# A change to a kernel

A Trainium2 kernel in raw Bass. Each change is traced through the code before it is run; then its result is given, and at the end why.

## The inputs

From the reference program:

~~~python
D_MODEL = 1024
BATCH = 1
SEQ = 1024
DEPTH = 1
MEM_LEN = 256
HEAD_DIM = 64
EPS = 1e-6
N_LRU_HEADS = 6
D_LRU = N_LRU_HEADS * HEAD_DIM
CONV_WIDTH = 4
LRU_C = 8.0
N_SWA_HEADS = 6
N_SWA_KV = 2
SWA_GROUP = N_SWA_HEADS // N_SWA_KV
D_SWA = N_SWA_HEADS * HEAD_DIM
D_SWA_KV = N_SWA_KV * HEAD_DIM
WINDOW = 128
BLOCK = 128
N_MEM_HEADS = 4
D_MEM = N_MEM_HEADS * HEAD_DIM
D_MIX = D_LRU + D_SWA + D_MEM
D_IN = 2 * D_LRU + D_SWA + 2 * D_SWA_KV + D_MEM
N_EXPERTS = 32
TOP_K = 4
D_FF = D_MODEL
SWIGLU_ALPHA = 1.702
SWIGLU_LIMIT = 7.0
MOE_BLOCK = 128
kernel_name = "hymba_style_rglru_swa_sink_mem_moe"
_drawn_inputs = setup_inputs
def setup_inputs(seed: int = 0) -> dict:
    key = jax.random.key(seed)
    ks = jax.random.split(key, 32)
    f32 = jnp.float32
    L = DEPTH
    def nrm(k, shape, scale):
        return jax.random.normal(k, shape, f32) * scale
    def gain(k, shape):
        return 1.0 + 0.05 * jax.random.normal(k, shape, f32)
    u = jax.random.uniform(ks[8], (L, D_LRU), f32, 0.9, 0.999)
    a0 = u ** (1.0 / LRU_C)
    lam = jnp.log(a0) - jnp.log1p(-a0)
    return {
        "x": jax.random.normal(ks[0], (BATCH, SEQ, D_MODEL), f32),
        "mem": jax.random.normal(ks[1], (BATCH, MEM_LEN, D_MODEL), f32),
        "g_mix": gain(ks[2], (L, D_MODEL)),
        "w_in": nrm(ks[3], (L, D_MODEL, D_IN), D_MODEL ** -0.5),
        "conv_w": nrm(ks[4], (L, CONV_WIDTH, D_LRU), CONV_WIDTH ** -0.5),
        "conv_b": nrm(ks[5], (L, D_LRU), 0.02),
        "lru_wa": nrm(ks[6], (L, N_LRU_HEADS, HEAD_DIM, HEAD_DIM), HEAD_DIM ** -0.5),
        "lru_ba": nrm(ks[7], (L, D_LRU), 0.02),
        "lru_wx": nrm(ks[9], (L, N_LRU_HEADS, HEAD_DIM, HEAD_DIM), HEAD_DIM ** -0.5),
        "lru_bx": nrm(ks[10], (L, D_LRU), 0.02),
        "lru_lambda": lam,
        "q_norm_swa": gain(ks[11], (L, HEAD_DIM)),
        "k_norm_swa": gain(ks[12], (L, HEAD_DIM)),
        "swa_sinks": nrm(ks[13], (L, N_SWA_HEADS), 0.5),
        "g_mem": gain(ks[14], (L, D_MODEL)),
        "w_mem_kv": nrm(ks[15], (L, D_MODEL, 2 * D_MEM), D_MODEL ** -0.5),
        "q_norm_mem": gain(ks[16], (L, HEAD_DIM)),
        "k_norm_mem": gain(ks[17], (L, HEAD_DIM)),
        "g_out_lru": gain(ks[18], (L, D_LRU)),
        "g_out_swa": gain(ks[19], (L, D_SWA)),
        "g_out_mem": gain(ks[20], (L, D_MEM)),
        "w_out": nrm(ks[21], (L, D_MIX, D_MODEL), D_MIX ** -0.5),
        "g_ffn": gain(ks[22], (L, D_MODEL)),
        "w_router": nrm(ks[23], (L, D_MODEL, N_EXPERTS), D_MODEL ** -0.5),
        "b_router": nrm(ks[24], (L, N_EXPERTS), 0.01),
        "w1": nrm(ks[25], (L, N_EXPERTS, D_MODEL, 2 * D_FF), D_MODEL ** -0.5),
        "b1": nrm(ks[26], (L, N_EXPERTS, 2 * D_FF), 0.02),
        "w2": nrm(ks[27], (L, N_EXPERTS, D_FF, D_MODEL), D_FF ** -0.5),
        "b2": nrm(ks[28], (L, N_EXPERTS, D_MODEL), 0.02),
    }
def setup_inputs(seed=0):
    import zlib
    import numpy as np
    out = dict(_drawn_inputs(seed))
    spreads = {}
    factors = {'lru_ba': 6.807, 'lru_bx': 3.945, 'swa_sinks': 6.046, 'b1': 6.773, 'b2': 7.801}
    for name, (base, spread) in spreads.items():
        noise = np.random.default_rng([zlib.crc32(name.encode()), seed]).standard_normal(out[name].shape)
        drawn = base * np.exp(spread * noise) if base else spread * noise
        out[name] = __import__('jax').numpy.asarray(drawn.astype(out[name].dtype))
    for name, factor in factors.items():
        out[name] = (out[name] * factor).astype(out[name].dtype)
    return out
~~~

## The kernel

This version passes the check below. Parts that the changes do not touch are left out, as marked.

~~~python
from contextlib import ExitStack
import concourse.bass as bass
from concourse import mybir
F32 = mybir.dt.float32
F32R = mybir.dt.float32r
F16 = mybir.dt.float16
BF16 = mybir.dt.bfloat16
I32 = mybir.dt.int32
U32 = mybir.dt.uint32
ALU = mybir.AluOpType
ACT = mybir.ActivationFunctionType
AX_X = mybir.AxisListType.X
P = 128
D = 1024
S = 1024
NT = S // P
KD = D // P
MEM = 256
DH = 64
NQ = 6
NM = 4
DL = 384
LT = DL // P
E = 32
TOPK = 4
FF = 1024
HALF = 512
EPS = 1e-6
LIMIT = 7.0
ALPHA = 1.702
PASS = 2 * P
MAXPART = S // PASS
NPASS = 50
XW = D + E
SLOT = 2048
NSLOT = 12
NPART = 2 * NSLOT
RAW = 6
SPLIT = 8
LEAD = 6
WHOLE = (8, 10)
AHEAD_OOB = 1 << 20
LRU, GATE, Q, K, V, QM = 0, 3, 6, 9, 10, 11
NCT = 13
C_GMIX, C_GMEM, C_CONVW, C_CONVB, C_BA, C_BX, C_LAM, C_QS, C_KS, C_QM, C_KM, C_GOL, C_GOS, C_GOM = (
    0, 8, 16, 28, 31, 34, 37, 40, 41, 42, 43, 44, 47, 50)
NCOL = 52
C_EPS, C_SP8, C_NSP8 = 52, 53, 56
NVEC = 10 + 8
NPOOLC = 11
NRT = 3
def hymba_layer(nc, x, mem, g_mix, w_in, conv_w, conv_b, lru_wa, lru_ba, lru_wx, lru_bx, lru_lambda,
# ... lines 53 to 55 left out
    with ExitStack() as ctx:
        def sb(name, shape, dt=F32):
            return ctx.enter_context(nc.sbuf_tensor(name, shape, dt))
        def sem(name):
            return ctx.enter_context(nc.semaphore(name))
        ring = sb("ring", [P, RAW * SLOT])
        km = sb("km", [P, 2, MEM])
        vm = sb("vm", [P, 2, MEM])
        ident = sb("ident", [P, P])
        st = sb("st", [P, 128])
        maskb = sb("maskb", [P, NT, E], BF16)
        top8 = sb("top8", [P, NT, 8])
        idx8 = sb("idx8", [P, NT, 8], U32)
        idxf = sb("idxf", [P, NT, 8])
        iota_e = sb("iota_e", [P, E])
        iota_p = sb("iota_p", [P, 1])
        tri = sb("tri", [P, P], BF16)
        onesb = sb("onesb", [P, P], BF16)
        tokid = sb("tokid", [P, NT], F16)
        cnt = sb("cnt", [P, E])
        npass = sb("npass", [P, E])
        cum = sb("cum", [P, E])
        ptab = sb("ptab", [P, 3])
        TE, TPART, TTWO, TDBL, TALL = 0, P, 2 * P, 3 * P, 4 * P
        ttab = sb("ttab", [1, 4 * P + 1], I32)
        dblrow = sb("dblrow", [1, 2 * P])
        credit = sb("credit", [P, 16])
        idx_next = sb("idx_next", [P, 2], I32)
        idx_cur = sb("idx_cur", [P, 2], I32)
        no_index = sb("no_index", [P, 2], I32)
        pad = sb("pad", [P, 2])
        gate_cur = sb("gate_cur", [P, 2])
        early = ExitStack()
        def sb_early(name, shape, dt=F32):
            return early.enter_context(nc.sbuf_tensor(name, shape, dt))
        work = sb_early("work", [P, 14336])
        uT = sb_early("uT", [P, NCT, S])
        xh = sb_early("xh", [P, NT, D])
        wB = ring[:, 0:6144].rearrange("p (k c) -> p k c", k=KD)
        wV = ring[:, 6144:7168].rearrange("p (k c) -> p k c", k=KD)
        mem_sb = ring[:, 7168:9216].rearrange("p (t d) -> p t d", t=2)
        sqtmp = ring[:, 9216:11264].rearrange("p (i t) -> p i t", i=2)
        band = ring[:, 11264:11776].rearrange("p (i k) -> p i k", i=2)
        wA = [work[:, 3072 * i:3072 * (i + 1)].rearrange("p (k c) -> p k c", k=KD) for i in range(2)]
        xnT = work[:, 6144:14336].rearrange("p (k t) -> p k t", k=KD)
        w_out_sb = work[:, 6144:14336].rearrange("p (k c) -> p k c", k=KD)
        lru_tmp = work[:, 0:6144].rearrange("p (i t) -> p i t", i=6)
        scores_sb = ring[:, 0:4608].rearrange("p (b h k) -> p b h k", b=3, h=NQ)
        probsT = ring[:, 4608:6144].rearrange("p (j q) -> p j q", j=12)
        o_sb = ring[:, 6144:6912].rearrange("p (b c) -> p b c", b=2)
        o_sq = ring[:, 11776:12160]
        xs = uT[:, 5:9, :]
        w_mem = uT[:, 9:13, :].rearrange("p a b -> p (a b)").rearrange("p (k c) -> p k c", k=KD)
        ms = uT[:, 3:5, :]
        sqscr = uT[:, 0, :]
        memT_v = uT[:, 1:3, :].rearrange("p a b -> p (a b)").rearrange("p (k t) -> p k t", k=KD)
        kz = [[lru_tmp[:, 1, :], lru_tmp[:, 0, :]], [ring[:, 8192:9216], lru_tmp[:, 2, :]]]
# ... lines 113 to 115 left out
        NH = 14
# ... lines 117 to 125 left out
        def col(i, n=1):
            return vecs[:, i:i + n]
# ... lines 128 to 159 left out
        ps = ctx.enter_context(nc.psum_tensor("ps", [P, 8, HALF], F32))
# ... lines 161 to 184 left out
        sc_done, sc_out, nmx_ready, exp_done, sink_in, sink_exp = map(
            sem, "sc_done sc_out nmx_ready exp_done sink_in sink_exp".split())
        pt_done, pt_act, pt_dve, pv_done, o_ready, o_ss, yt_done, yt_out = map(
            sem, "pt_done pt_act pt_dve pv_done o_ready o_ss yt_done yt_out".split())
        grp_ms, grp_root, grp_rs = sem("grp_ms"), sem("grp_root"), sem("grp_rs")
        op_done, op_out, h_sq, h_ms, h_root, xr_ready = map(
            sem, "op_done op_out h_sq h_ms h_root xr_ready".split())
        xt_done, xt_out, lg_done, lg_out = map(sem, "xt_done xt_out lg_done lg_out".split())
        ex_in, ex_done, mask_ready, pos_done, gates_ready, gt_done, gt_out, init_mm, init_ready = map(
            sem, "ex_in ex_done mask_ready pos_done gates_ready gt_done gt_out init_mm init_ready".split())
        ptab_ready, ttab_ps, ttab_ready = sem("ptab_ready"), sem("ttab_ps"), sem("ttab_ready")
        slot_in = [sem(f"slot_in{i}") for i in range(RAW)]
        hi_ready = sem("hi_ready")
        raw_done = [sem(f"raw_done{i}") for i in range(RAW)]
        w_used, y_half = sem("w_used"), sem("y_half")
        b1_in, b1_zero, b1_plus, b1_hi, b1_lo, sel_ready, b1_turned = map(
            sem, "b1_in b1_zero b1_plus b1_hi b1_lo sel_ready b1_turned".split())
        onehot_ready, ids_done, idx_ready, idxcur_ready, gate_copied = map(
            sem, "onehot_ready ids_done idx_ready idxcur_ready gate_copied".split())
        xg_in = sem("xg_in")
        (scattered, h_free, gel_ready, act_ready, at_done,
         ahi_ready, alo_ready, combined, xgt_done, xhi_ready, xlo_ready) = (
            [sem(f"{n}{g}") for g in range(2)] for n in
            ("scattered h_free gel_ready act_ready at_done "
             "ahi_ready alo_ready combined xgt_done xhi_ready xlo_ready").split())
        vec_ps, vec_ready, lam_in, lam_exp, gw_in, rroot_ready, spread, lru_gained, kz_zero, padded = map(
            sem, "vec_ps vec_ready lam_in lam_exp gw_in rroot_ready spread lru_gained kz_zero padded".split())
        zeroed, moe_step = sem("zeroed"), sem("moe_step")
        units = [(h, LRU + c) for h in range(2) for c in range(LT)]
        units += [(h, c) for c in (K, Q, Q + 1, Q + 2, QM, QM + 1, GATE, GATE + 1, GATE + 2, V) for h in range(2)]
        upos = {u: i for i, u in enumerate(units)}
        def unit_bank(i):
            return i % 4 if units[i][1] != V else 6 + units[i][0]
        normt = [(uT[:, K, :], S, C_KS), (km[:, :, :].rearrange("p a b -> p (a b)"), 2 * MEM, C_KM)]
        normt += [(uT[:, Q + i, :], S, C_QS) for i in range(3)] + [(uT[:, QM + i, :], S, C_QM) for i in range(2)]
        norm_units = [(0, 0), (1, 0)] + [(h, n) for h in range(2) for n, (_, w, _) in enumerate(normt) if n and h < w // HALF]
        items = [(kind, b) for b in range(NT) for kind in ("swa", "mem")]
        def heads(kind):
            return NQ if kind == "swa" else NM
        def score_banks(kind):
            return [(h, h + 1) for h in range(0, heads(kind), 2)]
        scb, hc, ytc = [0], [0], [0]
        for kind, _ in items:
            scb.append(scb[-1] + len(score_banks(kind)))
            hc.append(hc[-1] + heads(kind))
            ytc.append(ytc[-1] + heads(kind) // 2)
        ptac = [0]
        for kind, _ in items:
            ptac.append(ptac[-1] + (heads(kind) // 2 + 1) // 2)
        def whole_of(groups):
            return WHOLE if len(groups) == 1 else ()
        def next_x_bank(groups):
            return 5 if len(groups) == 1 else 4
        def ids_bank(groups):
            return 3 if len(groups) == 1 else 6
        def y_bank(groups, g, b):
            return 6 - 4 * b + g if len(groups) == 2 else 1 + 3 * b
        def counted(h, whole):
            return 3 if h % 2 == 0 and h // 2 - 1 in whole else 1
        def part(h):
            return ring[:, (h // 2 % RAW) * SLOT + (h % 2) * (SLOT // 2):(h // 2 % RAW) * SLOT + (h % 2 + 1) * (SLOT // 2)].rearrange(
                "p (k c) -> p k c", k=2)
        def pairs_apart(a):
            return a.rearrange("p k (c two) -> p k two c", two=2)
        def halves_of(a):
            return a.rearrange("p k (two c) -> p k two c", two=2)
        def slot(s):
            return ring[:, (s % RAW) * SLOT:(s % RAW + 1) * SLOT].rearrange("p (k c) -> p k c", k=4)
# ... lines 253 to 259 left out
        def load_vectors(eng, which):
            for base, k, at, n, src in vector_rows[which::2]:
                eng.dma_start(vrow[base:base + k, at:at + n], src).then_inc(vec_in, 16)
# ... lines 263 to 271 left out
            def load_wA(i):
                sp.dma_start(wA[i], wv[:, :, i * DL:(i + 1) * DL]).then_inc(wA_in[i], 16)
# ... lines 274 to 293 left out
            def load_slot(e, s):
                if s < 8:
                    src = w1v[bass.ds(e, 1), :, 4 * (s % 2):4 * (s % 2) + 4, HALF * (s // 2):HALF * (s // 2) + HALF]
                else:
                    src = w2v[bass.ds(e, 1), :, 2 * (s - 8):2 * (s - 8) + 2, :]
                dst = slot(s) if s < 8 else slot(s).rearrange("p (k b) c -> p k (b c)", k=2)
                sp.dma_start(dst, src.rearrange("o p k c -> (o p) k c")).then_inc(slot_in[s % RAW], 16)
# ... lines 301 to 328 left out
        def _(po):
# ... lines 330 to 372 left out
            for t in (kz[0][0], kz[0][1], kz[1][1]):
                po.memset(t, 0.0).then_inc(kz_zero, 1)
            for c in range(LT):
                u = uT[:, LRU + c, :]
                po.wait_ge(ylru, c + 1)
                po.tensor_tensor(lru_tmp[:, 3 + c, :], u, u, ALU.mult).then_inc(lru_sq, 1)
                po.wait_ge(lru_sq, c + 1)
                po.tensor_scalar(u, u, col(C_GOL + c), None, ALU.mult).then_inc(lru_gained, 1)
            for i in range(NT):
                po.wait_ge(xr_ready, i + 1)
                po.dma_start(xrows[i * P:(i + 1) * P, 0:D], xrow[i % 2]).then_inc(xrow_out[i % 2], 16)
            for i in range(2):
                po.wait_ge(xrow_out[i], 16 * NT // 2)
            po.wait_ge(op_done, 6 * NT)
            po.wait_ge(xt_done, 2 * NT)
            po.memset(gatesT, 0.0).then_inc(padded, 1)
            po.memset(b2_sb, 0.0).then_inc(padded, 1)
            po.memset(b1_raw, 0.0).then_inc(b1_zero, 1)
            po.memset(xg[:, :, :], 0.0).then_inc(zeroed, 1)
            po.iota(iota_s[:, :], [[1, S + PASS]], base=0, channel_multiplier=0,
                    allow_small_or_imprecise_dtypes=True).then_inc(zeroed, 1)
            po.wait_ge(lg_done, NT)
            po.memset(limit[:, 0, :], LIMIT).then_inc(zeroed, 1)
            po.memset(limit[:, 1, :], LIMIT + 1.0).then_inc(zeroed, 1)
            po.wait_ge(gates_ready, 1)
            po.dma_start(xrows.rearrange("(t p) c -> p t c", p=P)[:, :, D:XW], gates[:, :, :]).then_inc(gates_out, 16)
            po.wait_ge(gates_out, 16)
            none_reg, last_row = po.alloc_register("none"), po.alloc_register("last_row")
            po.reg_mov(none_reg, 0)
            def by_index(idx, g):
                return bass.IndirectOffsetOnAxis(ap=idx[:, g:g + 1], axis=0)
            def gather_x():
                po.wait_ge(zeroed, 2)
                for g in range(2):
                    po.reg_add(last_row, none_reg, S - 1)
                    po.indirect_dma_start(out=xg[:, g, :], out_offset=None, in_=xrows[:, :],
                                          in_offset=by_index(idx_next, g),
                                          bounds_check=last_row, oob_is_err=False).then_inc(xg_in, 16)
            po.wait_ge(idx_ready, 1)
            gather_x()
            for s in range(LEAD):
                po.wait_ge(hi_ready, s + 1)
                po.tensor_tensor(halves_of(w_lo[s][:, :, :]), pairs_apart(part(s)), halves_of(w_hi[s][:, :, :].bitcast(F32)),
                                 ALU.subtract).then_inc(raw_done[s // 2], 1)
            po.wait_ge(init_out, 16 * NT)
            po.memset(no_index[:, :], 0).then_inc(zeroed, 1)
            po.wait_ge(zeroed, 5)
            total = po.value_load(ttab[0:1, TALL:TALL + 1], min_val=1, max_val=NPASS)
            with po.Fori(0, total) as p:
                two = po.value_load(ttab[0:1, bass.ds(p + TTWO, 1)], min_val=0, max_val=1)
                dbl = po.value_load(ttab[0:1, bass.ds(p + TDBL, 1)], min_val=0, max_val=NPASS)
                before = (p, dbl)
                def body(groups):
                    po.tensor_tensor(idx_cur[:, :], idx_next[:, :], no_index[:, :], ALU.add).then_inc(idxcur_ready, 1)
                    po.wait_ge(idx_ready, p + 2)
                    for g in groups:
                        po.wait_ge(xgt_done[g], before[g] + 1)
                    po.wait_ge(gate_copied, p + 1)
                    gather_x()
                    po.wait_ge(idxcur_ready, p + 1)
                    for g in groups:
                        po.wait_ge(combined[g], before[g] * 2 + 4)
                        po.reg_add(last_row, none_reg, S - 1)
                        po.indirect_dma_start(out=out[0], out_offset=by_index(idx_cur, g), in_=y[:, g, :],
                                              in_offset=None, bounds_check=last_row, oob_is_err=False,
                                              compute_op=ALU.add).then_inc(scattered[g], 16)
                    for g in groups:
                        po.wait_ge(scattered[g], before[g] * 16 + 16)
                with po.If(two > 0):
                    body((0, 1))
                with po.Else():
                    body((0,))
            po.wait_ge(xg_in, total * 32 + 32)
        @block.scalar
        def _(act_e):
            load_vectors(act_e, 1)
            def root_of_mean(n):
                a, b = ((0, 2), (2, 6), (6, 10))[n]
                act_e.wait_ge(ms_ready, n + 1)
                act_e.activation(st[:, 32 + a:32 + b], st[:, 16 + a:16 + b], ACT.Sqrt).then_inc(rt_ready, 1)
            act_e.wait_ge(mem_in, 16)
            for t in range(2):
                if t:
                    act_e.wait_ge(sq_sum, 1)
                act_e.activation(sqscr, mem_sb[:, t, :], ACT.Square, accum_out=st[:, t:t + 1]).then_inc(sq_sum, 1)
            root_of_mean(0)
            act_e.wait_ge(lam_in, 1)
            act_e.activation(lamt[:, 1, :], lamt[:, 1, :], ACT.Exp).then_inc(lam_exp, 1)
            for h in range(2):
                act_e.wait_ge(x_in[h], 16)
                for t in range(4):
                    i = 4 * h + t
                    act_e.wait_ge(sq_sum, i + 2)
                    act_e.activation(sqscr, xh[:, i, :], ACT.Square,
                                     accum_out=st[:, 2 + i:3 + i]).then_inc(sq_sum, 1)
# ... lines 468 to 472 left out
            def take_unit(i):
                h, c = units[i]
                act_e.wait_ge(in_done, i + 1)
                if i == 0:
                    act_e.wait_ge(sq_sum, 10)
                act_e.activation(uT[:, c, h * HALF:(h + 1) * HALF], ps[:, unit_bank(i), :], ACT.Copy).then_inc(in_out, 1)
# ... lines 479 to 491 left out
            def norm_square(n):
                t, w, g = normt[n]
                if n == 1:
                    act_e.wait_ge(mkv_out, 4)
                else:
                    act_e.wait_ge(in_out, upos[(1, (K, None, Q, Q + 1, Q + 2, QM, QM + 1)[n])] + 1)
                if n >= 2:
                    act_e.wait_ge(nss, n - 1)
                act_e.activation(sqtmp[:, n % 2, 0:w], t, ACT.Square).then_inc(nsq, 1)
# ... lines 501 to 542 left out
            def take_probs(j):
                kind, b = items[j]
                for k in range(0, heads(kind) // 2, 2):
                    act_e.wait_ge(pt_done, ytc[j] + k + 1)
                    if j:
                        act_e.wait_ge(pv_done, j)
                    act_e.activation(probsT[:, 4 * k:4 * k + 4, :], ps[:, 4, :].rearrange("p (a b) -> p a b", a=4),
                                     ACT.Copy).then_inc(pt_act, 1)
            def take_o(j):
                kind, b = items[j]
                w = heads(kind) * DH
                act_e.wait_ge(o_ready, j + 1)
                if j:
                    act_e.wait_ge(o_ss, j)
                act_e.activation(o_sq[:, 0:w], o_sb[:, j % 2, 0:w], ACT.Square,
                                 accum_out=st[:, 96 + j:97 + j]).then_inc(o_ss, 1)
# ... lines 559 to 590 left out
            def take_xhi(n, g, bank):
                act_e.wait_ge(xgt_done[g], n)
                act_e.activation(xT_hi[g][:, :, :], ps[:, bank:bank + 2, :].rearrange("p m (a b) -> p (m a) b", a=4),
                                 ACT.Copy).then_inc(xhi_ready[g], 1)
# ... lines 595 to 606 left out
            act_e.wait_ge(lg_done, NT)
            act_e.activation(b1w[:, :].rearrange("p (j two c) -> p j two c", j=4, two=2),
                             b1_raw.rearrange("p (j c two) -> p j two c", j=4, two=2), ACT.Copy).then_inc(b1_hi, 1)
            act_e.wait_ge(init_out, 16 * NT)
            total = act_e.value_load(ttab[0:1, TALL:TALL + 1], min_val=1, max_val=NPASS)
            with act_e.Fori(0, total) as p:
                two = act_e.value_load(ttab[0:1, bass.ds(p + TTWO, 1)], min_val=0, max_val=1)
                dbl = act_e.value_load(ttab[0:1, bass.ds(p + TDBL, 1)], min_val=0, max_val=NPASS)
                p24 = act_e.snap(p * NPART)
                p32 = act_e.snap(p * 32)
                pieces = (act_e.snap(p * 4), act_e.snap(dbl * 4))
                def body(groups):
                    whole = whole_of(groups)
                    def split_hi(s):
                        if s in whole:
                            return
                        act_e.wait_ge(slot_in[s % RAW], p32 + 16 * (s // RAW + 1))
                        for h in (2 * s, 2 * s + 1):
                            act_e.wait_ge(w_used, p24 + (h + 1 - (SPLIT if s - SPLIT // 2 in whole else 0)))
                            hi, raw = w_hi[h % SPLIT][:, :, :], part(h)
                            if s % NSLOT < 8:
                                hi, raw = halves_of(hi), pairs_apart(raw)
                            act_e.activation(hi, raw, ACT.Copy).then_inc(hi_ready, counted(h, whole))
                    def gelu(j):
                        for g in groups:
                            act_e.wait_ge(h_free[g], pieces[g] + (j + 3))
                            if j >= 2:
                                act_e.wait_ge(act_ready[g], pieces[g] + (j - 1))
                            act_e.activation(gel[:, g, j % 2, :], hm[:, g, j % 2, 0:HALF // 2],
                                             ACT.Gelu_apprx_sigmoid).then_inc(gel_ready[g], 1)
# ... lines 637 to 649 left out
                    def combine(b):
                        if b == 0:
                            act_e.wait_ge(idxcur_ready, p + 1)
                            act_e.wait_ge(gate_copied, p + 1)
                            act_e.wait_ge(y_half, p + 1)
                        else:
                            act_e.wait_ge(w_used, p24 + (SPLIT + NPART))
                        for g in groups:
                            act_e.activation(y[:, g, b * HALF:(b + 1) * HALF], ps[:, y_bank(groups, g, b), :], ACT.Copy,
                                             scale=gate_cur[:, g:g + 1]).then_inc(combined[g], 1)
                    split_hi(3)
                    if len(groups) == 2:
# ... lines 662 to 677 left out
                    combine(1)
                with act_e.If(two > 0):
                    body((0, 1))
                with act_e.Else():
                    body((0,))
        @block.tensor
        def _(pe):
# ... lines 685 to 688 left out
            def bank_of_transposes():
                n = tb[0]
                tb[0] += 1
                if n >= 4:
                    pe.wait_ge(tr_out, n - 3)
                return 4 + n % 4
# ... lines 695 to 702 left out
            def x_transposes(h):
                pe.wait_ge(scaled, 2 + h)
                for k in range(KD):
                    b = bank_of_transposes()
                    for t in range(4):
                        m = pe.transpose(ps[:, b, t * P:(t + 1) * P], xs[:, t, k * P:(k + 1) * P], ident[:, :])
                    m.then_inc(tr_done, 1)
# ... lines 710 to 749 left out
            def gate_products(c):
                pe.wait_ge(conv_done, c + 1)
                pe.wait_ge(gw_in, 64)
                if c == 0:
                    pe.wait_ge(tr_out, 20)
                else:
                    pe.wait_ge(gate_act, 4 * c)
                for g in range(2):
                    for h in range(2):
                        pe.matmul(ps[:, 4 + 2 * g + h, :], gate_w[:, g, c, :], lru_s[:, 0, h * HALF:(h + 1) * HALF],
                                  start=True, stop=True).then_inc(gate_mm, 1)
            def norm_sum(n):
                t, w, g = normt[n]
                if n == 0:
                    pe.wait_ge(pool_const, NPOOLC)
                    pe.wait_ge(gate_act, 4 * LT)
                pe.wait_ge(nsq, n + 1)
                for h in range(w // HALF):
                    m = pe.matmul(ps[0:NH, 4 + h, :], headcol[:, NH - 2 * n:2 * NH - 2 * n],
                                  sqtmp[:, n % 2, h * HALF:(h + 1) * HALF],
                                  start=n == 0, stop=n == len(normt) - 1)
                m.then_inc(nss, 1)
            def norm_spread(u):
                h, n = norm_units[u]
                pe.wait_ge(rroot_ready, h + 1)
                if u >= 4:
                    pe.wait_ge(normed, u - 3)
                pe.matmul(ps[:, 4 + u % 4, :], headrow[:, 2 * n:2 * n + 2, :].rearrange("p a b -> p (a b)"),
                          rroot[:, h * HALF:(h + 1) * HALF], start=True, stop=True).then_inc(spread, 1)
# ... lines 779 to 845 left out
            def transpose_o(j):
                kind, b = items[j]
                pe.wait_ge(o_ready, j + 1)
                if j:
                    pe.wait_ge(yt_out, ytc[j])
                for t in range(heads(kind) // 2):
                    m = pe.transpose(ps[:, 7, t * P:(t + 1) * P], o_sb[:, j % 2, t * P:(t + 1) * P], ident[:, :])
                m.then_inc(yt_done, 1)
# ... lines 854 to 878 left out
            def project(i):
                kk = 0
                for g, tiles in enumerate(groups):
                    for half in range(2):
                        if i:
                            pe.wait_ge(op_out, 6 * (i - 1) + 2 * g + half + 1)
                        for n, c in enumerate(tiles):
                            m = pe.matmul(ps[:, 2 * g + half, :], uT[:, c, i * P:(i + 1) * P],
                                          w_out_sb[:, kk + n, half * HALF:(half + 1) * HALF],
                                          start=n == 0, stop=n == len(tiles) - 1)
                        m.then_inc(op_done, 1)
                    kk += len(tiles)
# ... lines 891 to 910 left out
            def token_ids(n, bank):
                pe.wait_ge(onehot_ready, n)
                for g in range(2):
                    for i in range(NT):
                        m = pe.matmul(ps[:, bank, g:g + 1], onehot[:, i, g * P:(g + 1) * P], tokid[:, i:i + 1],
                                      start=i == 0, stop=i == NT - 1)
                m.then_inc(ids_done, 1)
# ... lines 918 to 944 left out
            for i in range(2 * KD):
                m = pe.transpose(ps[:, 1, i * E:(i + 1) * E],
                                 b1_raw[0:E, (i // 2) * 2 * P:(i // 2 + 1) * 2 * P].rearrange("p (c two) -> p two c", two=2)[:, i % 2, :],
                                 ident[0:E, 0:E])
            m.then_inc(b1_turned, 1)
            def transpose_x(g, bank):
                for k in range(KD):
                    m = pe.transpose(ps[:, bank + k // 4, k % 4 * P:(k % 4 + 1) * P], xg[:, g, k * P:(k + 1) * P],
                                     ident[:, :])
                m.then_inc(xgt_done[g], 1)
            def three(acc, hi, lo, whi, wlo, first, last, shared=False):
                pe.matmul(acc, hi, whi, start=first, stop=False, skip_group_check=shared)
                pe.matmul(acc, hi, wlo, start=False, stop=False, skip_group_check=shared)
                return pe.matmul(acc, lo, whi, start=False, stop=last, skip_group_check=shared)
            pe.wait_ge(idx_ready, 1)
            pe.wait_ge(xg_in, 32)
            transpose_x(0, 4)
            total = pe.value_load(ttab[0:1, TALL:TALL + 1], min_val=1, max_val=NPASS)
            with pe.Fori(0, total) as p:
                two = pe.value_load(ttab[0:1, bass.ds(p + TTWO, 1)], min_val=0, max_val=1)
                dbl = pe.value_load(ttab[0:1, bass.ds(p + TDBL, 1)], min_val=0, max_val=NPASS)
                uses = pe.snap(p * (NPART // RAW))
# ... lines 967 to 970 left out
                def body(groups):
                    whole = whole_of(groups)
                    def wait_words(h):
                        s = h // 2
                        if s in whole:
                            pe.wait_ge(slot_in[s % RAW], p32 + 16 * (s // RAW + 1))
                        else:
                            pe.wait_ge(raw_done[s % RAW], uses + (2 * (s // RAW) + h % 2 + 1))
# ... lines 979 to 991 left out
                    def up(s, g):
                        j, kh = s // 2, s % 2
                        wait_words(2 * s)
                        if kh == 0:
                            if j == 0 and g:
                                pe.wait_ge(combined[0], halves[0] + 1)
                            elif j == 1:
                                pe.wait_ge(combined[0], halves[0] + 2)
                            pe.wait_ge(h_free[g], pieces[g] + (j + 1))
                            if j == 0:
                                pe.wait_ge(xlo_ready[g], nth[g] + 1)
                        acc = ps[:, 2 * (j % 2) + g, :]
                        if kh == 1:
                            if j == 0:
                                pe.wait_ge(b1_lo, 1)
                                pe.wait_ge(sel_ready, p + 1)
                            pe.matmul(acc, sel[:, :], b1w[:, j * HALF:(j + 1) * HALF], start=False, stop=False)
                        for k in range(4):
                            kk = 4 * kh + k
# ... lines 1011 to 1017 left out
                    def up_turned(s):
                        j, kh = s // 2, s % 2
                        for h in (2 * s, 2 * s + 1):
                            wait_words(h)
                            for f in range(2):
                                if h % 4 == 0:
                                    if j == 1:
                                        pe.wait_ge(combined[f], halves[f] + 2)
                                    pe.wait_ge(h_free[f], pieces[f] + (j + 1))
                                for o in range(2):
# ... lines 1028 to 1068 left out
                    if len(groups) == 2:
                        for g in groups:
                            pe.wait_ge(combined[g], halves[g] + 1)
                        transpose_x(1, 6)
                        up(1, 0)
# ... lines 1074 to 1076 left out
                    else:
                        pe.wait_ge(combined[1], halves[1] + 2)
                        token_ids(p + 2, ids_bank(groups))
                        up(1, 0)
# ... lines 1081 to 1090 left out
                    for g in range(2):
                        pe.wait_ge(combined[g], halves[g] + 2)
                    transpose_x(0, next_x_bank(groups))
                    down(8, 0)
# ... lines 1095 to 1104 left out
                    for s in (10, 11):
                        down(s, 0)
                        down(s, 1)
                with pe.If(two > 0):
                    body((0, 1))
                with pe.Else():
                    body((0,))
        @block.vector
        def _(dve):
            chain = [0]
            def link(ins):
                chain[0] += 1
                ins.then_inc(dve_step, 1)
                dve.wait_ge(dve_step, chain[0])
# ... lines 1119 to 1122 left out
            L = [lamt[:, i, :] for i in range(6)]
            link(dve.tensor_scalar(L[0], lam, -1.0, None, ALU.mult))
            dve.tensor_tensor(L[1], L[0], lam, ALU.min).then_inc(lam_in, 1)
            dve.memset(credit[:, 3:4], 0.0).then_inc(vec_ready, 1)
            for n, (a, b) in enumerate(((0, 2), (2, 6), (6, 10))):
# ... lines 1128 to 1133 left out
                for t in range(a, b):
                    if t < 2:
                        m = dve.tensor_scalar(ms[:, t, :], mem_sb[:, t, :], st[:, 16 + t:17 + t], None, ALU.mult)
                    else:
                        m = dve.tensor_scalar(xs[:, (t - 2) % 4, :], xh[:, t - 2, :], st[:, 16 + t:17 + t], None, ALU.mult)
                m.then_inc(scaled, 1)
                if n == 0:
                    for k in range(0, KD, 2):
                        dve.wait_ge(tr_done, k // 2 + 1)
                        for kk in range(2):
                            m = dve.tensor_scalar(memT_v[:, k + kk, :], ps[:, 4 + (k // 2) % 4, kk * MEM:(kk + 1) * MEM],
                                                  col(C_GMEM + k + kk), None, ALU.mult)
                        m.then_inc(tr_out, 1)
                else:
                    h = n - 1
                    for k in range(KD):
                        u = 4 + 8 * h + k
                        dve.wait_ge(tr_done, u + 1)
                        dve.tensor_scalar(xnT[:, k, h * HALF:(h + 1) * HALF], ps[:, 4 + u % 4, :], col(C_GMIX + k), None,
                                          ALU.mult).then_inc(tr_out, 1)
            dve.wait_ge(lam_exp, 1)
            link(dve.tensor_scalar(L[2], L[1], 2.0, None, ALU.add))
            link(dve.reciprocal(L[2], L[2]))
            link(dve.tensor_tensor(L[2], L[1], L[2], ALU.mult))
            link(dve.tensor_tensor(L[3], L[2], L[2], ALU.mult))
            link(dve.tensor_scalar(L[4], L[3], 1.0 / 17, 1.0 / 15, ALU.mult, ALU.add))
            for d in (13, 11, 9, 7, 5, 3, 1):
                link(dve.tensor_tensor(L[4], L[4], L[3], ALU.mult))
                link(dve.tensor_scalar(L[4], L[4], 1.0 / d, None, ALU.add))
            link(dve.scalar_tensor_tensor(out=L[4], in0=L[4], scalar=2.0, in1=L[2], op0=ALU.mult, op1=ALU.mult))
            link(dve.scalar_tensor_tensor(out=L[4], in0=L[0], scalar=0.0, in1=L[4], op0=ALU.max, op1=ALU.add))
            dve.tensor_scalar(col(C_NSP8, LT), L[4], -8.0, None, ALU.mult)
            dve.tensor_scalar(col(C_SP8, LT), L[4], 8.0, None, ALU.mult).then_inc(dve_const, 1)
            for c in range(LT):
                u, xc = uT[:, LRU + c, :], lru_s[:, 0, :]
# ... lines 1169 to 1198 left out
            for u, (h, n) in enumerate(norm_units):
                t, w, g = normt[n]
                dve.wait_ge(spread, u + 1)
                if n == 1:
                    dve.wait_ge(kz_zero, 1)
                    for o in (0, 1):
                        r = slice(o * DH, (o + 1) * DH)
                        m = dve.scalar_tensor_tensor(out=kmz[r, o::2, :], in0=km[r, :, :], scalar=col(g)[r],
                                                     in1=ps[r, 4 + u % 4, :].rearrange("p (a b) -> p a b", a=2),
# ... lines 1208 to 1215 left out
            dve.wait_ge(pool_const, NPOOLC)
            link(dve.tensor_scalar(st[:, 88:94], sinkb[:, :], -1.0, None, ALU.mult))
            def softmax_in(j):
                kind, b = items[j]
                nh = heads(kind)
                sc = scores_sb[:, j % 3, 0:nh, :]
                for k, hs in enumerate(score_banks(kind)):
# ... lines 1223 to 1238 left out
                    else:
                        dve.tensor_scalar(dst, src, scale, None, ALU.mult).then_inc(sc_out, 1)
                dve.wait_ge(sc_out, scb[j + 1])
                mx = nmx[j % 3][:, 0:nh]
# ... lines 1243 to 1248 left out
                else:
                    dve.tensor_scalar(mx, mx, -1.0, None, ALU.mult).then_inc(nmx_ready, 1)
            def softmax_out(j):
                kind, b = items[j]
# ... lines 1253 to 1263 left out
            def normalise(j):
                kind, b = items[j]
                nh = heads(kind)
                sums = row_sums[j % 3][:, 0:nh]
                dve.wait_ge(pv_done, j + 1)
                if j >= 2:
                    dve.wait_ge(o_ss, j - 1)
                    dve.wait_ge(yt_done, j - 1)
                dve.tensor_tensor(o_sb[:, j % 2, 0:nh * DH].rearrange("p (h d) -> p h d", h=nh),
                                  ps[:, 6, 0:nh * DH].rearrange("p (h d) -> p h d", h=nh),
                                  sums.rearrange("p (h a) -> p h a", a=1).to_broadcast([P, nh, DH]),
                                  ALU.mult).then_inc(o_ready, 1)
            def take_y(j):
                kind, b = items[j]
                dve.wait_ge(yt_done, j + 1)
                base, g = (Q, C_GOS) if kind == "swa" else (QM, C_GOM)
                for t in range(heads(kind) // 2):
                    dve.tensor_scalar(uT[:, base + t, b * P:(b + 1) * P], ps[:, 7, t * P:(t + 1) * P], col(g + t), None,
                                      ALU.mult).then_inc(yt_out, 1)
            softmax_in(0)
# ... lines 1284 to 1308 left out
            def residual(i):
                if i % 4 == 0:
                    dve.wait_ge(x_again[i // 4], 16)
                for g in range(3):
                    for half in range(2):
                        n = 6 * i + 2 * g + half
                        dve.wait_ge(op_done, n + 1)
                        if g:
                            dve.wait_ge(op_out, n - 1)
                        hh = xh[:, i, half * HALF:(half + 1) * HALF]
                        dve.scalar_tensor_tensor(out=hh, in0=ps[:, 2 * g + half, :], scalar=grp[:, 8 * g + i:8 * g + i + 1],
                                                 in1=hh, op0=ALU.mult, op1=ALU.add).then_inc(op_out, 1)
            def ffn_norm(i):
                dve.wait_ge(h_sq, i + 1)
                dve.tensor_scalar(st[:, 8 + i:9 + i], st[:, i:i + 1], 1.0 / D, EPS, ALU.mult, ALU.add).then_inc(h_ms, 1)
                dve.wait_ge(h_root, i + 1)
                link(dve.reciprocal(st[:, 24 + i:25 + i], st[:, 16 + i:17 + i]))
                if i >= 2:
                    dve.wait_ge(xt_done, 2 * (i - 2) + 2)
                    dve.wait_ge(xrow_out[i % 2], 16 * (i // 2))
                dve.scalar_tensor_tensor(out=xrow[i % 2], in0=xh[:, i, :], scalar=st[:, 24 + i:25 + i], in1=gbc,
                                         op0=ALU.mult, op1=ALU.mult).then_inc(xr_ready, 1)
            def take_logits(i):
                dve.wait_ge(lg_done, i + 1)
                dve.tensor_tensor(lg[:, i, :], ps[:, 7, 0:E], b_rt[:, :], ALU.add).then_inc(lg_out, 1)
# ... lines 1334 to 1384 left out
            link(dve.scalar_tensor_tensor(out=st[:, 20:21], in0=ptab[:, 1:2], scalar=float(-PASS), in1=st[:, 19:20],
                                          op0=ALU.mult, op1=ALU.add))
            dve.tensor_scalar(ptab[:, 2:3], st[:, 20:21], float(P), None, ALU.is_gt).then_inc(ptab_ready, 1)
            link(dve.tensor_copy(ttab[0:1, TALL:TALL + 1], cum[0:1, E - 1:E]))
            dve.wait_ge(ttab_ps, 1)
# ... lines 1390 to 1394 left out
            dve.wait_ge(ttab_ready, 1)
            dve.wait_ge(zeroed, 4)
            total = dve.value_load(ttab[0:1, TALL:TALL + 1], min_val=1, max_val=NPASS)
            def make_onehot(n):
                e = dve.value_load(ttab[0:1, bass.ds(n + TE, 1)], min_val=0, max_val=E - 1)
                part = dve.value_load(ttab[0:1, bass.ds(n + TPART, 1)], min_val=0, max_val=MAXPART)
                slots = iota_s[:, bass.ds(part * PASS, PASS)]
                for i in range(NT):
                    m = dve.tensor_scalar(onehot[:, i, :], slots, posm[:, i, bass.ds(e, 1)], None, ALU.is_equal)
                m.then_inc(onehot_ready, 1)
            def make_idx(n, bank):
                dve.wait_ge(ids_done, n)
                dve.tensor_scalar(pad[:, :], ps[:, bank, 0:2], 0.0, float(AHEAD_OOB), ALU.is_equal, ALU.mult).then_inc(moe_step, 1)
                dve.wait_ge(moe_step, n)
                dve.scalar_tensor_tensor(out=idx_next[:, :], in0=ps[:, bank, 0:2], scalar=-1.0, in1=pad[:, :],
                                         op0=ALU.add, op1=ALU.add).then_inc(idx_ready, 1)
            def minus_hi(lo, x, hi):
                return dve.tensor_tensor(lo, x, hi.bitcast(F32), ALU.subtract)
            def take_xlo(n, g, bank):
                dve.wait_ge(xhi_ready[g], n)
                minus_hi(xT_lo[g][:, :, :], ps[:, bank:bank + 2, :].rearrange("p m (a b) -> p (m a) b", a=4),
                         xT_hi[g][:, :, :]).then_inc(xlo_ready[g], 1)
            for g in range(2):
                dve.memset(credit[:, g:g + 1], 0.0).then_inc(h_free[g], 2)
                dve.memset(credit[:, 2 + g:3 + g], 0.0).then_inc(combined[g], 2)
            dve.memset(credit[:, 4:5], 0.0).then_inc(w_used, SPLIT)
            dve.wait_ge(xr_ready, NT)
# ... lines 1422 to 1425 left out
            odd = b1_raw[0:2 * E, :].rearrange("p (n two) -> p two n", two=2)[:, 1, :]
            dve.tensor_scalar(odd, odd, 1.0, None, ALU.add).then_inc(b1_plus, 1)
            for u in range(2 * NT):
                i, half = u // 2, u % 2
# ... lines 1430 to 1439 left out
            with dve.Fori(0, total) as p:
# ... lines 1441 to 1447 left out
                def body(groups):
                    whole = whole_of(groups)
                    def split_lo(s):
                        if s in whole:
                            return
                        for h in (2 * s, 2 * s + 1):
                            dve.wait_ge(hi_ready, p24 + (h + 1))
                            lo, raw, hi = w_lo[h % SPLIT][:, :, :], part(h), w_hi[h % SPLIT][:, :, :]
                            if s % NSLOT < 8:
                                lo, raw, hi = halves_of(lo), pairs_apart(raw), halves_of(hi)
                            minus_hi(lo, raw, hi).then_inc(raw_done[s % RAW], 1)
# ... lines 1459 to 1478 left out
                    def times_gelu(j):
                        for g in groups:
                            dve.wait_ge(gel_ready[g], pieces[g] + (j + 1))
                            dve.wait_ge(h_free[g], pieces[g] + (j + 3))
                            if j == 3 and len(groups) == 2:
                                dve.wait_ge(alo_ready[g], pieces[g] + 2)
                            elif j >= 2:
                                dve.wait_ge(at_done[g], pieces[g] + (j - 1))
                            dve.scalar_tensor_tensor(out=act[:, g, j % 2, :], scalar=1.0 - LIMIT, op0=ALU.max,
                                                     in0=hm[:, g, j % 2, HALF // 2:HALF],
                                                     in1=gel[:, g, j % 2, :], op1=ALU.mult).then_inc(act_ready[g], 1)
# ... lines 1490 to 1503 left out
                    def select_expert():
                        dve.tensor_tensor(sel[:, :], ident[:, bass.ds(e, 1)].to_broadcast([P, P]),
                                          ident[:, bass.ds(e + E, 1)].to_broadcast([P, P]), ALU.add).then_inc(sel_ready, 1)
                    def take_gates():
                        dve.wait_ge(combined[0], p * 2 + 2)
                        dve.wait_ge(combined[1], dbl * 2 + 2)
                        dve.wait_ge(xg_in, p * 32 + 32)
                        dve.tensor_copy(gate_cur[:, :].rearrange("p (g a) -> p g a", a=1),
                                        xg[:, :, bass.ds(e + D, 1)]).then_inc(gate_copied, 1)
# ... lines 1513 to 1518 left out
                    for j in range(4):
# ... lines 1520 to 1523 left out
                        if j == 0:
                            dve.wait_ge(idxcur_ready, p + 1)
                            make_idx(p + 2, ids_bank(groups))
                        if j == 3:
# ... lines 1528 to 1547 left out
_INS = ["x", "mem", "g_mix", "w_in", "conv_w", "conv_b", "lru_wa", "lru_ba", "lru_wx", "lru_bx", "lru_lambda",
        "q_norm_swa", "k_norm_swa", "swa_sinks", "g_mem", "w_mem_kv", "q_norm_mem", "k_norm_mem",
        "g_out_lru", "g_out_swa", "g_out_mem", "w_out", "g_ffn", "w_router", "b_router", "w1", "b1", "w2", "b2"]
def kernel(**inputs):
# ... lines 1552 to 1556 left out
    for name in _INS:
        a = _np.ascontiguousarray(inputs[name])
        arrays[f"in_{name}"] = a
        args.append(nc.dram_tensor(f"in_{name}", a.shape, mybir.dt.from_np(a.dtype), kind="ExternalInput").ap())
    xrows = nc.dram_tensor("token_rows", (S, XW), F32, kind="Internal").ap()
    out = nc.dram_tensor("out", (1, S, D), F32, kind="ExternalOutput").ap()
# ... lines 1563 to 1566 left out
~~~

## The check

Each version is built for the chip and then run in the instruction-level simulator with its race detector on. The run must end, and the outputs must be finite and agree with the reference within bounds. A version can fail by a data race, a semaphore race, a deadlock, NaN or inf, wrong values, a read of memory that it has not written, or a refusal by the build. The simulator fills memory that was never written with NaN and refuses most reads of bytes that still belong to an earlier tile. The race detector takes semaphore waits and drains, with what follows from them, as order. Queue order serves between TensorE's matmuls and transposes, except in the row-tile case below; on another engine it does not order a compute instruction's write after an earlier compute instruction's read, whatever the distance. It also counts as data races, when nothing orders them, two engines on one PSUM bank and 32-partition quadrant, reads included; two matmuls from different row tiles of one tiling mode into one bank and quadrant; and two Pool instructions in which different Q7 cores both read or both write the same 16 partitions, the cores being counted from each operand's start partition. A wait on an engine's compute instruction covers its earlier compute instructions. Most reads of SBUF or PSUM bytes last written under another tensor's name are refused, padding included.

## Change 1, to the kernel above

~~~diff
--- before.py
+++ after.py
@@ -430,14 +430,16 @@
                     po.wait_ge(gate_copied, p + 1)
                     gather_x()
                     po.wait_ge(idxcur_ready, p + 1)
+                    for b in range(2):
+                        cols = slice(b * HALF, (b + 1) * HALF)
+                        for g in groups:
+                            po.wait_ge(combined[g], before[g] * 2 + (3 + b))
+                            po.reg_add(last_row, none_reg, S - 1)
+                            po.indirect_dma_start(out=out[0][:, cols], out_offset=by_index(idx_cur, g), in_=y[:, g, cols],
+                                                  in_offset=None, bounds_check=last_row, oob_is_err=False,
+                                                  compute_op=ALU.add).then_inc(scattered[g], 16)
                     for g in groups:
-                        po.wait_ge(combined[g], before[g] * 2 + 4)
-                        po.reg_add(last_row, none_reg, S - 1)
-                        po.indirect_dma_start(out=out[0], out_offset=by_index(idx_cur, g), in_=y[:, g, :],
-                                              in_offset=None, bounds_check=last_row, oob_is_err=False,
-                                              compute_op=ALU.add).then_inc(scattered[g], 16)
-                    for g in groups:
-                        po.wait_ge(scattered[g], before[g] * 16 + 16)
+                        po.wait_ge(scattered[g], before[g] * 32 + 32)
                 with po.If(two > 0):
                     body((0, 1))
                 with po.Else():
~~~

### Trace

1. The diff has one hunk, inside the Pool engine's `body(groups)`. It replaces one scatter per group (all 1024 columns of `y[:, g, :]` into `out[0]`) by two scatters per group. Each covers `cols` = 0:512 or 512:1024 of both `y` and `out[0]`, and b is the outer loop. The wait on `combined[g]` becomes `before[g] * 2 + (3 + b)`. `scattered[g]` now gains 32 a pass, and the closing wait becomes `before[g] * 32 + 32`. No buffer, PSUM bank or tensor name is added.

2. Does `combined[g]` at +3 mean that the first half of `y` is written? The DVE gives a credit with `.then_inc(combined[g], 2)`. In each body, `combine(0)` writes `y[:, g, 0:512]` with one increment per group, and `combine(1)` writes columns 512:1024 with another.
   - Pass 0, g=0: the credit gives 2, `combine(0)` gives 3, `combine(1)` gives 4. The waits are 3 and 4.
   - Pass 5, g=0: the count starts at 12, and the waits are 13 and 14.
   - Last pass, total-1: the waits are 2·total+1 and 2·total+2, the latter being the final count.
   
   Both increments come from ACT instructions in the printed order, so value 3 can only follow the first half. This closes on the two `combine` writes.

3. Group 1 counts only the passes with two groups. `before = (p, dbl)`, and `combine` increments `combined[1]` only for `g in groups`. If pass 3 is the second double pass with dbl=1, `combined[1]` is 4 on entry, then 5 and 6; the waits are 1·2+3=5 and 1·2+4=6. A single pass increments neither `combined[1]` nor `scattered[1]`. These agree as long as the table's dbl counts earlier double passes, which is the meaning the old wait also required.

4. Can the early scatter read `y` while ACT writes it? After +3, the DMA reads bytes 0 to 2047 of group g's row, while `combine(1)` writes bytes 2048 to 4095. The ranges are disjoint. The second scatter reads the upper half only after +4. This closes on `cols` and `b * HALF:(b + 1) * HALF` being the same split.

5. Can the next pass overwrite `y` before the scatters have read it? In pass p+1, `combine(0)` waits `idxcur_ready` at p+2. Pool makes that increment with the `idx_cur` add at the head of pass p+1, after pass p's closing wait on `scattered` in program order. `combine(1)` follows in ACT order and also waits on `w_used`. The overwrite of `idx_cur` itself comes after the same closing wait. Both reuses are ordered.

6. Does the closing wait cover both DMAs?
   - Pass 0: two DMAs each add 16, and the wait is 32.
   - Pass 7: the count on entry is 224, and the wait is 256.
   - Last pass: the wait is 32·total.
   
   The Trainium skill's DMA page warns that two DMAs in flight on one semaphore can meet a wait meant for the first alone. No wait lies between the two here. The only printed wait asks for the full sum of everything issued, so no partial mix can meet it. In the previous pass the count had also reached its whole sum before anything new was issued. For group 1 the same holds with 32·dbl+32. No printed line outside this block waits on `scattered`.

7. Do two scatters in flight touch the same bytes of `out`? For one g, b=0 and b=1 write different columns of the same rows. For one b, groups 0 and 1 are the two 128-slot parts of one 256-slot pass, and `make_onehot` compares each slot to `posm` for one expert e, so a token has one slot and the rows differ. Empty slots get 2^20-1 from `make_idx` and lie past `S - 1`. With `oob_is_err=False` they are skipped. The skill warns that an accumulate loses a write landing in between on the same bytes; scatters of different passes may share rows, but the closing wait at 32 separates them. The initial fill of `out` concerns the first scatter; Pool's `po.wait_ge(init_out, 16 * NT)` stands before the loop and is untouched.

8. Does the earlier issue create a cycle? Pool now blocks first on `combine(0)` and then on `combine(1)`. The Pool work that others need in a pass, the `idx_cur` increment and `gather_x()`, is issued before either wait. `combine(1)` depends on `w_used` from TensorE. The new scatters supply no signal that TensorE, ACT or DVE await in the same pass. Inside the b loop, g=1 at +3 is waited before g=0 at +4, but ACT's `combine(0)` covers all groups before `combine(1)`. No cycle appears in printed lines; parts of `down` and of the bodies are left out.

9. Is the sliced operand addressed properly? `out[0][:, cols]` has shape [1024, 512], row step 1024, and start 0 or 512; `y[:, g, cols]` is [128, 512]. The shapes agree, and the last dim is contiguous at 2 KiB. The index is on axis 0, whose step remains 1024 elements, so row r starts at 1024r+512b. The bound is a row number, unaffected by the column cut. `last_row` is remade with `reg_add` before each DMA, so no stale bound is used. The issuing queue is GpSimd, which the DMA page gives for indirect and accumulating transfers. Whether the builder takes the row multiplier from the step or the sliced shape, or accepts a start of 512 on an indexed operand, is not shown; the Trainium skill does not say. A multiplier of 512 would misplace rows.

10. Weighing: the riskiest new access is the b=1 accumulate into `out[0][:, 512:1024]`, in flight beside b=0. The column split and the closing wait at `before[g] * 32 + 32` cover it. Reading `y` early is covered by the +3 and +4 waits. The remaining doubt is the builder's handling of a column-sliced indexed destination, where refusal or misplaced rows would be the failure. The printed lines show no fault, so the forecast is a pass with that doubt left.

Verdict before the run: it passes the check (chance of passing: 57 in 100).

### Result

The version was refused by the build.

~~~text
AssertionError: indirect_dma_start: the indexed AP [[1024, 1024], [1, 512]] (in_ when in_offset is given, out when out_offset is given) must be contiguous. The chip reads each indexed row at base + index * (product of the sizes after the offset axis) and ignores the AP's strides. Index a contiguous view instead, for example flatten the tensor and multiply the indices by the real row stride.
  line 1565, in kernel: hymba_layer(nc, *args, xrows, out)
  line 328, in hymba_layer: @block.gpsimd
  line 444, in _: body((0, 1))
  line 438, in body: po.indirect_dma_start(out=out[0][:, cols], out_offset=by_index(idx_cur, g), in_=y[:, g, cols],
~~~

## Trying a fix

Step 9 named this doubt: the column-sliced destination of line 438. The message's [[1024, 1024], [1, 512]] has rows of 512 elements at stride 1024, and the chip would step index * 512. A repair can supply a contiguous view of 512-column rows, doubled indices plus b, and a bound of 2 * S - 1.

~~~diff
--- before.py
+++ after.py
@@ -82,5 +82,5 @@
         credit = sb("credit", [P, 16])
         idx_next = sb("idx_next", [P, 2], I32)
-        idx_cur = sb("idx_cur", [P, 2], I32)
+        idx_cur = sb("idx_cur", [P, 4], I32)
         no_index = sb("no_index", [P, 2], I32)
         pad = sb("pad", [P, 2])
@@ -424,5 +424,6 @@
                 before = (p, dbl)
                 def body(groups):
-                    po.tensor_tensor(idx_cur[:, :], idx_next[:, :], no_index[:, :], ALU.add).then_inc(idxcur_ready, 1)
+                    po.tensor_tensor(idx_cur[:, 0:2], idx_next[:, :], idx_next[:, :], ALU.add)
+                    po.tensor_scalar(idx_cur[:, 2:4], idx_next[:, :], 2.0, 1.0, ALU.mult, ALU.add).then_inc(idxcur_ready, 1)
                     po.wait_ge(idx_ready, p + 2)
                     for g in groups:
@@ -435,6 +436,7 @@
                         for g in groups:
                             po.wait_ge(combined[g], before[g] * 2 + (3 + b))
-                            po.reg_add(last_row, none_reg, S - 1)
-                            po.indirect_dma_start(out=out[0][:, cols], out_offset=by_index(idx_cur, g), in_=y[:, g, cols],
+                            po.reg_add(last_row, none_reg, 2 * S - 1)
+                            po.indirect_dma_start(out=out[0].rearrange("s (b c) -> (s b) c", b=2),
+                                                  out_offset=by_index(idx_cur, 2 * b + g), in_=y[:, g, cols],
                                                   in_offset=None, bounds_check=last_row, oob_is_err=False,
                                                   compute_op=ALU.add).then_inc(scattered[g], 16)
~~~

Row 2r + b of the [2048, 512] view is half b of token r, so the view is contiguous and the address right. Empty slots give 2097150 or 2097151, beyond 2047, and are exact in fp32. The increment on the second Pool instruction covers both index writes. New risks are the two-operation int32 `tensor_scalar` on Pool, eight more bytes per partition, and a race over half-row scatters that the refusal hid. These seem small. Chance of passing: 77 in 100.

The patched version passed the check.

The run confirms the 2048-row view, the doubled indices and the 2047 bound together, with the two-operation `tensor_scalar` on int32; the patched version was not run on a chip. The patch cures the fault and keeps the four half-row scatters of a double pass and the early +3 wait of the two with b=0. It gives up nothing of the change. In the printed lines `no_index` is now filled and never read; its `memset` still supplies an increment towards `po.wait_ge(zeroed, 5)`.

## Why change 1 failed

The rule comes from the message: the indexed side of an indirect DMA must be contiguous, because a row is addressed as base + index × (product of the sizes after the offset axis) and the AP's strides are ignored. With half-width rows, index r would name element 512r + 512b where 1024r + 512b was meant. Before the change, `out=out[0]` had product and row step both 1024.

On a chip. The build refuses this version, so no program exists and nothing reaches a chip.

The trace in hindsight. The forecast was wrong. Step 9 reached the deciding place and left it. It took the row multiplier from the step ("row r starts at 1024r+512b"), then wrote that "A multiplier of 512 would misplace rows", and step 10 still forecast a pass. The message states the contiguity rule. The printed code did show the condition: `out` is `(1, S, D)` with D = 1024, `cols` is 512 wide, and `by_index` gives only an index column and `axis=0`, with no row stride of its own. The indexed operands printed before the change, `xrows[:, :]` and `out[0]`, were full-width contiguous views, so the sliced one was the new case. Step 7's separation of b=0 from b=1, on which step 10 leans, took the same row step of 1024 for granted: with a multiplier of 512, index r at b=1 names the same elements as index r+1 at b=0.

Step 2's reason holds: the ACT queue is strict FIFO and a wait on an engine's compute instruction covers its earlier compute instructions, so value 3 can only follow the first half. The counts of steps 2 and 6 hold as well, and the patched version, which keeps those waits, passed with them.

To carry over. When a change alters the view on the indexed side of an indirect DMA, check that the view is contiguous, so that the product of the sizes after the offset axis is the real row step. If it is not contiguous, the builder refuses the operand.
